# A change to a kernel

A Trainium2 kernel in raw Bass. Each change is traced through the code before it is run; then its result is given, and at the end why.

## The inputs

From the reference program:

~~~python
D_MODEL = 1024
BATCH = 1
SEQ = 128
DEPTH = 4
DEC_BATCH = 1
DEC_SEQ = 256
PAST_LEN = 128
GRID_W = 64
N_MIXERS = 4
N_LAYERS_POOL = (DEPTH + 3) // 4
N_LAYERS_SSD = (DEPTH + 2) // 4
N_LAYERS_CONV = (DEPTH + 1) // 4
N_LAYERS_ATTN = DEPTH // 4
N_MOD = 6
EPS = 1e-6
POOL_WINDOWS = (2, 4, 8, 16)
POOL_GROUP = D_MODEL // len(POOL_WINDOWS)
SSD_D_INNER = 2 * D_MODEL
SSD_HEAD_DIM = 64
SSD_HEADS = SSD_D_INNER // SSD_HEAD_DIM
SSD_GROUPS = 8
SSD_STATE = 128
SSD_CONV = 3
SSD_CHUNK = 128
SSD_GN = SSD_GROUPS * SSD_STATE
SSD_CONV_DIM = SSD_D_INNER + 2 * SSD_GN
SSD_IN_DIM = SSD_D_INNER + SSD_CONV_DIM + 2 * SSD_HEADS
CONF_KERNEL = 31
ATTN_HEADS = 8
ATTN_KV_HEADS = 2
ATTN_HEAD_DIM = 128
ROPE_THETA = 10000.0
Q_BLOCK = 128
FFN_DIM = 2816
FFN_CONV = 3
kernel_name = 'hybrid_diffusion_prefix_trunk_step'
~~~

The reference program's inputs, by name, type and shape:

~~~text
x_prompt: float32 [1, 128, 1024]
x_sample: float32 [1, 256, 1024]
state_ssd: float32 [1, 1, 2, 32, 64, 128]
cache_k: float32 [1, 1, 128, 2, 128]
cache_v: float32 [1, 1, 128, 2, 128]
c: float32 [1, 1024]
c_ctx: float32 [1024]
w_mod: float32 [4, 1024, 6144]
b_mod: float32 [4, 6144]
norm_g: float32 [4, 4, 1024]
pool_w: float32 [1, 4, 256, 256]
pool_scale: float32 [1, 1024]
ssd_w_in: float32 [1, 1024, 6208]
ssd_conv_w: float32 [1, 3, 4096]
ssd_conv_b: float32 [1, 4096]
ssd_dt_bias: float32 [1, 2, 32]
ssd_a_log: float32 [1, 2, 32]
ssd_d: float32 [1, 2, 32]
ssd_norm_g: float32 [1, 2048]
ssd_w_out: float32 [1, 2048, 1024]
conf_w_in: float32 [1, 1024, 2048]
conf_b_in: float32 [1, 2048]
conf_dw: float32 [1, 31, 1024]
conf_dw_b: float32 [1, 1024]
conf_ln_g: float32 [1, 1024]
conf_ln_b: float32 [1, 1024]
conf_w_out: float32 [1, 1024, 1024]
conf_b_out: float32 [1, 1024]
attn_w_qkv: float32 [1, 1024, 1536]
attn_q_g: float32 [1, 128]
attn_k_g: float32 [1, 128]
attn_w_o: float32 [1, 1024, 1024]
ffn_w_in: float32 [4, 1024, 5632]
ffn_dw: float32 [4, 3, 5632]
ffn_dw_b: float32 [4, 5632]
ffn_w_out: float32 [4, 2816, 1024]
~~~

## The kernel

This version passes the check below. Parts that the changes do not touch are left out, as marked.

~~~python
from contextlib import ExitStack
import numpy as np
import concourse.bass as bass
from concourse import mybir
F32 = mybir.dt.float32
F32R = mybir.dt.float32r
BF16 = mybir.dt.bfloat16
ALU = mybir.AluOpType
ACT = mybir.ActivationFunctionType
AX = mybir.AxisListType
P = 128
D = 1024
KD = D // P
# ... lines 14 to 27 left out
INNER = 2048
SSD_HEADS, HEAD = 32, 64
GROUPS, STATE = 8, 128
HPG = SSD_HEADS // GROUPS
GW = HPG * HEAD
KI = INNER // P
CONV_TILES = KI + 2 * GROUPS
# ... lines 35 to 41 stand in the diff
CGAP_AT = [REACH, 2 * REACH + 1 + CTX]
CONVOLVED = CGAP - TAPS31 + 1
CONV_DVE = 3
CONV_PE = KD - CONV_DVE
# ... lines 46 to 57 left out
C_DWB, C_LNG, C_LNB, C_ALL = (C_BIN + k * KD for k in (2, 3, 4, 5))
AH, AKV, AD = 8, 2, 128
REP = AH // AKV
PAST = 128
# ... lines 62 to 66 left out
A_COS, A_SIN, A_PERM, A_G, A_V, A_ALL = 0, LAT, 2 * LAT, 2 * LAT + AD, 2 * LAT + AD + 2, 2 * LAT + AD + 2 + AKV * AD
SLOTS = 4
# ... lines 69 to 99 left out
        s.n0, s.conv0 = n, conv
# ... lines 101 to 114 left out
    slot, uses, before, last, count = [], [], [], {}, {}
# ... lines 116 to 124 left out
def build_trunk(nc, a, out):
    lin, order, owner, dve_at = plan()
    phases, mod_slot, mod_uses, mod_before = mod_plan()
    chunks = len(owner)
    with ExitStack() as ctx:
        def sb(name, shape, dt=F32, stack=ctx):
            return stack.enter_context(nc.sbuf_tensor(name, shape, dt))
        def sem(name):
            return ctx.enter_context(nc.semaphore(name))
# ... lines 134 to 137 left out
        stage = sb("stage", [P, 2, KD, P])
        raw = sb("raw", [P, SLOTS, WIDE])
        w_hi = sb("w_hi", [P, SLOTS, WIDE], F32R)
        w_lo = sb("w_lo", [P, SLOTS, WIDE], F32R)
# ... lines 142 to 147 stand in the diff
        tri = sb("tri", [P, 2, P])
        modc = sb("modc", [P, 2, 6, 2, KD])
        coef = sb("coef", [P, 2, 4, 2, KD])
        gains = sb("gains", [P, DEPTH, 4, KD])
# ... lines 152 to 184 left out
        with ExitStack() as part:
            mod_y = []
            for i, count in enumerate((2, 3, 2)):
                with ExitStack() as under:
                    m = sb(f"mod_y{i}", [P, count, 2 * D], F32, under)
                mod_y += [(m, k) for k in range(count)]
                sb(f"mod_y_under{i}", [P, KI, COLS], F32, part)
        with ExitStack() as part:
            zt = sb("zt", [P, KI, COLS], F32, part)
# ... lines 194 to 202 stand in the diff
            y_lo = sb("y_lo", [P, KI, COLS], F32R, part)
        with ExitStack() as part:
            conf_tab = sb("conf_tab", [P, C_ALL], F32, part)
            linear_half = sb("linear_half", [P, HALF_SLOTS, COLS], F32, part)
# ... lines 207 to 230 left out
        g_hi, g_lo = g[:, :, 0, :], g[:, :, 1, :]
        flat_mod = mod_raw[:, :, :].rearrange("p s n -> p (s n)")
        flat_gb = gb[:, :, :].rearrange("p s n -> p (s n)")
        flat_wk = wk[:, :, :].rearrange("p s n -> p (s n)")
# ... lines 235 to 250 stand in the diff
        ln_sq = flat_wk[:, 0:4 * CONVOLVED].rearrange("p (s n) -> p s n", s=4)
        ln_std = flat_stage[:, 0:CONVOLVED]
        ln_inv = flat_stage[:, 512:512 + CONVOLVED]
        pair = [ctx.enter_context(nc.psum_tensor(f"pair{i}", [P, 1024], F32)) for i in range(4)]
        def bank(i):
            return pair[i // 2][:, i % 2 * 512:(i % 2 + 1) * 512]
# ... lines 257 to 270 left out
        w_loaded = [sem(f"w_loaded{i}") for i in range(SLOTS)]
# ... lines 272 to 314 left out
        z_dt = sem("z_dt")
        dt_pe = sem("dt_pe")
        dt_act = sem("dt_act")
        xbc_ready = sem("xbc_ready")
        s_turned = sem("s_turned")
        s_copied = sem("s_copied")
# ... lines 321 to 330 stand in the diff
        s_taken = sem("s_taken")
        s_y = sem("s_y")
        s_out = sem("s_out")
        state_loaded = [sem(f"state_loaded{i}") for i in range(2)]
# ... lines 335 to 408 left out
        def steps():
            for g in range(GROUPS):
                for c in range(3):
                    yield g, c, 3 * g + c, 2 * g + c - 1
# ... lines 413 to 418 stand in the diff
            return [(0, 1), (0,), (1,)][c]
        def units():
            for h in range(AH):
                for c in range(3):
# ... lines 423 to 442 left out
        class Chain:
            def __init__(self, engine, semaphore):
                self.engine, self.sem, self.n = engine, semaphore, 0
            def did(self, ins):
                ins.then_inc(self.sem, 1)
                self.n += 1
                return self.n
            def wait(self, n=None):
                self.engine.wait_ge(self.sem, self.n if n is None else n)
        @block.sync
        def _(sp):
# ... lines 454 to 460 left out
            def load_to(n):
                while done[0] < n:
                    m = done[0]
                    s = owner[m]
                    if m >= SLOTS:
                        sp.wait_ge(w_low_pool, m - SLOTS + 1)
                        sp.wait_ge(w_low_dve, dve_at[m - SLOTS])
                    sp.dma_start(raw[:, m % SLOTS, 0:s.width], a[s.name][m - s.n0]).then_inc(w_loaded[m % SLOTS], 16)
                    done[0] += 1
            def load_gate(t):
# ... lines 471 to 473 left out
                sp.dma_start(gb[:, :, :].rearrange("p s n -> p (s n)"),
                             rows_dram[2 + t:3 + t, :].broadcast_to([P, 2 * D])).then_inc(gb_loaded, 16)
# ... lines 476 to 482 left out
            sp.dma_start(rowc[:, :], a["pool_scale"].broadcast_to([P, D])).then_inc(loaded0, 16)
# ... lines 484 to 489 left out
            for r in range(2):
                sp.wait_ge(row_stored[r], 16)
                sp.dma_start(row0[:, r, :, :].rearrange("p s n -> p (s n)"),
                             rows_dram[r:r + 1, :].broadcast_to([P, 2 * D])).then_inc(row0_loaded, 16)
# ... lines 494 to 611 left out
        def _(pool):
            done = [0]
            def low_to(n):
                while done[0] < min(n, chunks):
                    m = done[0]
                    w = low_split(owner[m])
                    pool.wait_ge(w_rounded, m + 1)
                    pool.tensor_tensor(w_lo[:, m % SLOTS, 0:w], raw[:, m % SLOTS, 0:w],
                                       w_hi[:, m % SLOTS, 0:w].bitcast(F32), ALU.subtract).then_inc(w_low_pool, 1)
                    done[0] += 1
            def unit_low(t, c):
                e, cols = event(t, c), slice(AT[c], AT[c] + P)
                pool.wait_ge(h_hi_ready, e + 1)
                pool.tensor_tensor(h_lo[:, 0:4, cols], stage[:, e % 2, 0:4, :], h_hi[:, 0:4, cols].bitcast(F32),
                                   ALU.subtract).then_inc(h_lo_pool, 1)
# ... lines 627 to 633 left out
            pool.memset(ident[:, :], 0.0).then_inc(consts, 1)
# ... lines 635 to 638 left out
            pool.memset(tri[:, :, :], 1.0).then_inc(tri_init, 1)
            pool.memset(ones[:, :], 1.0).then_inc(consts, 1)
            pool.wait_ge(consts, 4)
            pool.wait_ge(tri_init, 1)
            for d in range(2):
                sign = -1 if d else 1
                pool.affine_select(out=tri[:, d, :], in_=tri[:, d, :], compare_op=ALU.is_ge, fill=0.0, base=0,
                                   pattern=[[sign, P]], channel_multiplier=-sign).then_inc(consts, 1)
# ... lines 647 to 653 stand in the diff
                        h0 = d * SSD_HEADS + g * HPG
                        ins = pool.tensor_tensor(x_end[:, d, :].rearrange("p (h q) -> p h q", h=HPG), xt,
# ... lines 656 to 668 stand in the diff
                            cs = c_scaled[v % 2][:, d, :].rearrange("p (h i) -> p h i", h=HPG)
                            c0 = AT[c]
                            pool.tensor_tensor(cs, cs, xbc[:, KI + GROUPS + g, c0:c0 + P].unsqueeze(1).broadcast_to(
                                [P, HPG, P]), ALU.mult).then_inc(s_cs, 1)
# ... lines 673 to 679 stand in the diff
                        pool.tensor_tensor(ssd_sum, ssd_sq[:, 0, :], ssd_sq[:, 1, :], ALU.add).then_inc(y_sq_added, 1)
# ... lines 681 to 686 stand in the diff
                pool.wait_ge(mod_used, end_pieces(3)[-1] + 1)
                end = 0
                for k, (_, w, _) in enumerate(STREAMS):
                    pool.memset(glu[:, :, end:CGAP_AT[k]], 0.0)
# ... lines 691 to 699 left out
            def rope_pool():
                n0 = lin["qk"].n0
                pool.wait_ge(attn_loaded, 32)
                for i, t in enumerate(QK_ORDER):
                    low_to(n0 + i + 5)
                    pool.wait_ge(qk_normed, i + 1)
                    to = q_turned[:, t, :] if t < AH else k_all[:, t - AH, PAST:]
                    pool.tensor_tensor(to, qkv[:, t, LAT0:LAT0 + LAT], attn_tab[:, A_COS:A_COS + LAT],
                                       ALU.mult).then_inc(qk_cos, 1)
            low_to(lin["pool"].n0 + 2)
            transition(0, lin["ffn_in0"].n0)
# ... lines 711 to 717 stand in the diff
                if l == 2:
                    conf_pool()
                    low_to(lin["conf_out"].n0 + KD)
                    transition(4, lin["ffn_in2"].n0)
                if l == 3:
                    rope_pool()
                    low_to(lin["attn_out"].n0 + KD)
# ... lines 725 to 729 left out
        def _(act):
            done = [0]
            def round_to(n):
                while done[0] < min(n, chunks):
                    m = done[0]
                    w = owner[m].width
                    act.wait_ge(w_loaded[m % SLOTS], 16 * (m // SLOTS + 1))
                    if m >= SLOTS:
                        act.wait_ge(w_used, m - SLOTS + 1)
                    act.activation(w_hi[:, m % SLOTS, 0:w], raw[:, m % SLOTS, 0:w], ACT.Copy).then_inc(w_rounded, 1)
                    done[0] += 1
            def root(i):
                act.wait_ge(ssq_ready, i + 1)
                act.activation(std[:, i:i + 1], ssq[:, i:i + 1], ACT.Sqrt, scale=1.0 / D,
                               bias=eps_col[:, 0:1]).then_inc(std_ready, 1)
# ... lines 745 to 765 left out
            def unit_stage(t, c):
# ... lines 767 to 774 left out
                for k in range(4):
                    ins = act.activation(stage[:, e % 2, k, :], pair[3][:, k * P:(k + 1) * P], ACT.Identity,
                                         scale=coef[:, l % 2, part, s, k:k + 1],
                                         bias=modc[:, l % 2, SHIFT1 if part else SHIFT0, s, k:k + 1])
                ins.then_inc(stage_act, 1)
            def unit_high(t, c):
# ... lines 781 to 783 left out
                act.activation(h_hi[:, :, cols], stage[:, e % 2, :, :], ACT.Copy).then_inc(h_hi_ready, 1)
# ... lines 785 to 800 left out
            def copy_row(r):
# ... lines 802 to 804 left out
                act.activation(grow[:, r % 2, :], ROW_BANK[0:16, 0:P], ACT.Copy).then_inc(row_copied, 1)
# ... lines 806 to 808 left out
            def ffn_in(l):
                s = lin[f"ffn_in{l}"]
                p0 = l * PAIRS
                for j in range(FFN_TILES):
                    c, pr = s.conv0 + j, j // 2
                    if j % 2 == 0 and j:
                        act.wait_ge(gate_ready, p0 + pr)
                        act.activation(g_hi[:, pr - 1, :], gate[:, (pr - 1) % 2, :], ACT.Copy).then_inc(g_hi_ready, 1)
                    act.wait_ge(w_used, s.n0 + j + 1)
                    act.activation(acc[:, j % 4, :], tile_bank(j)[:, 0:COLS], ACT.Identity, scale=taps[:, l, j, 1:2],
                                   bias=taps[:, l, j, 3:4]).then_inc(acc_ready, 1)
# ... lines 820 to 826 left out
                act.activation(g_hi[:, PAIRS - 1, :], gate[:, (PAIRS - 1) % 2, :], ACT.Copy).then_inc(g_hi_ready, 1)
            def ssd_conv():
                s = lin["ssd_conv"]
                for j in range(CONV_TILES):
                    act.wait_ge(w_used, s.n0 + j + 1)
                    act.activation(xbc[:, j, :], tile_bank(j)[:, 0:COLS], ACT.Identity, scale=ssd_taps[:, j, 1:2],
                                   bias=ssd_taps[:, j, 3:4]).then_inc(acc_ready, 1)
# ... lines 834 to 846 left out
            def dt_prepare():
                act.activation(rowc[:, 960:1024], dt_rows[:, 1, :], ACT.Exp).then_inc(dt_act, 1)
                act.wait_ge(w_used, lin["ssd_dt"].n0 + 1)
                act.activation(dt_columns, bank(7)[0:NDT, 0:COLS], ACT.Copy).then_inc(evac, 1)
                round_to(lin["ssd_dt"].n0 + 5)
                z_evac(0)
                act.wait_ge(z_dt, 3)
# ... lines 854 to 891 stand in the diff
                    act.wait_ge(yz_ready, m + 1)
                    if m >= 4:
                        act.wait_ge(y_sq_added, m - 4 if m > 4 else 1)
# ... lines 895 to 901 stand in the diff
            def conf_mix():
                s = lin["conf_in"]
                act.wait_ge(conf_loaded, 16)
                def conv_evac(k):
                    m = CONV_DVE + k
                    act.wait_ge(pe_tap, k + 1)
                    act.activation(convolved[:, m, :], bank(4 + k % 2)[:, 0:CONVOLVED], ACT.Identity,
                                   bias=conf_tab[:, C_DWB + m:C_DWB + m + 1]).then_inc(pe_conv, 1)
# ... lines 910 to 938 left out
                act.activation(ln_std, bank(7)[:, 0:CONVOLVED], ACT.Sqrt, scale=1.0 / D,
                               bias=eps_col[:, 0:1]).then_inc(ln_std_ready, 1)
                for m in range(KD + 1):
                    if m < KD:
                        act.wait_ge(ln_scaled, m + 1)
                        act.activation(convolved[:, m, :], convolved[:, m, :], ACT.Silu,
                                       scale=conf_tab[:, C_LNG + m:C_LNG + m + 1],
                                       bias=conf_tab[:, C_LNB + m:C_LNB + m + 1]).then_inc(mid_ready, 1)
# ... lines 947 to 952 left out
            def qk_mix():
                s = lin["qk"]
                for i in range(QK + 1):
# ... lines 956 to 965 left out
                    if i:
# ... lines 967 to 969 left out
                        act.activation(qk_std[:, (i - 1) % 2, :], bank(6 + (i - 1) % 2)[:, 0:COLS], ACT.Sqrt, scale=1.0 / AD,
                                       bias=eps_col[:, 0:1]).then_inc(qk_std_ready, 1)
# ... lines 972 to 979 left out
            def attn_act():
                for u in range(3 * AH + 3):
                    if u < 3 * AH:
# ... lines 983 to 987 left out
                        act.activation(prob[:, u % 2, 0:w], bank(u % 2)[:, 0:w], ACT.Exp, scale=SCALE,
                                       bias=neg_max[:, u % 2:u % 2 + 1], accum_out=row_sum[:, u % 2:u % 2 + 1]
# ... lines 990 to 1051 left out
        def _(vec):
            ch = Chain(vec, dve)
            done = [0]
            units_made = [0]
            def low_to(n):
                while done[0] < min(n, chunks):
                    m = done[0]
                    s = owner[m]
                    w0, w1 = low_split(s), s.width
                    if w0 < w1:
                        vec.wait_ge(w_rounded, m + 1)
                        vec.tensor_tensor(w_lo[:, m % SLOTS, w0:w1], raw[:, m % SLOTS, w0:w1],
                                          w_hi[:, m % SLOTS, w0:w1].bitcast(F32), ALU.subtract).then_inc(w_low_dve, 1)
                    done[0] += 1
# ... lines 1066 to 1100 left out
            def weigh(t, c):
                e, s = event(t, c), STREAM[c]
                to = wk[:, e % 2, :]
# ... lines 1104 to 1168 left out
            def ffn_in(l):
                s = lin[f"ffn_in{l}"]
                p0 = l * PAIRS
                for j in range(FFN_TILES):
# ... lines 1173 to 1175 left out
                    vec.scalar_tensor_tensor(out=acc[:, j % 4, 1:COLS], in0=b[:, 0:COLS - 1], scalar=taps[:, l, j, 0:1],
                                             in1=acc[:, j % 4, 1:COLS], op0=ALU.mult, op1=ALU.add).then_inc(tap_first, 1)
                    if j % 2 == 0 and j:
                        vec.wait_ge(g_hi_ready, p0 + pr)
                        vec.tensor_tensor(g_lo[:, pr - 1, :], gate[:, (pr - 1) % 2, :], g_hi[:, pr - 1, :].bitcast(F32),
                                          ALU.subtract).then_inc(g_lo_ready, 1)
                    vec.wait_ge(tap_first, c + 1)
                    vec.scalar_tensor_tensor(out=acc[:, j % 4, 0:COLS - 1], in0=b[:, 1:COLS], scalar=taps[:, l, j, 2:3],
                                             in1=acc[:, j % 4, 0:COLS - 1], op0=ALU.mult, op1=ALU.add).then_inc(conv_done, 1)
# ... lines 1185 to 1191 left out
                vec.tensor_tensor(g_lo[:, PAIRS - 1, :], gate[:, (PAIRS - 1) % 2, :], g_hi[:, PAIRS - 1, :].bitcast(F32),
                                  ALU.subtract).then_inc(g_lo_ready, 1)
            def ssd_conv():
                s = lin["ssd_conv"]
                for j in range(CONV_TILES):
# ... lines 1197 to 1199 left out
                    vec.scalar_tensor_tensor(out=xbc[:, j, 1:COLS], in0=b[:, 0:COLS - 1], scalar=ssd_taps[:, j, 0:1],
                                             in1=xbc[:, j, 1:COLS], op0=ALU.mult, op1=ALU.add).then_inc(tap_first, 1)
                    vec.wait_ge(tap_first, c + 1)
                    vec.scalar_tensor_tensor(out=xbc[:, j, 0:COLS - 1], in0=b[:, 1:COLS], scalar=ssd_taps[:, j, 2:3],
                                             in1=xbc[:, j, 0:COLS - 1], op0=ALU.mult, op1=ALU.add).then_inc(conv_done, 1)
                    low_to(s.n0 + j + 5)
                low_to(lin["ssd_z"].n0 + 4)
            def dt_prepare():
                n = [0]
                def link(ins):
                    n[0] += 1
                    ins.then_inc(z_dt, 1)
                    vec.wait_ge(z_dt, n[0])
                r, v, mag, e, q = (rowc[:, j * 192:(j + 1) * 192] for j in range(5))
                v3 = v.rearrange("p (c h) -> p c h", c=3)
                vec.wait_ge(dt_pe, 1)
# ... lines 1216 to 1219 left out
                vec.wait_ge(dt_act, 2)
                link(vec.tensor_scalar(r, e, 2.0, None, ALU.add))
                link(vec.reciprocal(r, r))
                link(vec.tensor_tensor(r, r, e, ALU.mult))
                link(vec.tensor_tensor(mag, r, r, ALU.mult))
                link(vec.tensor_scalar(q, mag, 1.0 / 15, None, ALU.mult))
                for k in (13, 11, 9, 7, 5, 3):
                    link(vec.scalar_tensor_tensor(out=q, in0=q, scalar=1.0 / k, in1=mag, op0=ALU.add, op1=ALU.mult))
                link(vec.scalar_tensor_tensor(out=q, in0=q, scalar=1.0, in1=r, op0=ALU.add, op1=ALU.mult))
# ... lines 1229 to 1249 stand in the diff
                ch.did(vec.tensor_tensor(skip, skip, ssd_cols[:, 1, :], ALU.add))
                ch.wait()
                def output(g, c, u):
                    vec.wait_ge(s_y, u + 1)
                    c0 = AT[c]
                    for t in range(2):
                        k = 2 * g + t
                        ins = vec.scalar_tensor_tensor(
                            out=xbc[:, k, c0:c0 + P], in0=xbc[:, k, c0:c0 + P], scalar=skip[:, k:k + 1],
                            in1=bank(4 + u % 2)[:, t * P:(t + 1) * P], op0=ALU.mult, op1=ALU.add)
                        if t:
                            ins.then_inc(s_out, 1)
                        else:
                            ch.did(ins)
                def take_state(g, c, u):
                    vec.wait_ge(s_state, u + 1)
                    if c == 0:
                        if g:
                            vec.wait_ge(state_stored, 16 * g)
                        vec.tensor_copy(state_new, bank(6).rearrange("p (d n) -> p d n", d=2)).then_inc(s_taken, 1)
                        return
                    d = c - 1
                    h0 = d * SSD_HEADS + g * HPG
                    if c == 1:
                        vec.wait_ge(state_loaded[g % 2], 16 * (g // 2 + 1))
                    if g:
                        vec.wait_ge(s_y, 3 * g)
                    n = ch.did(vec.tensor_tensor(
                        state1[:, d, :].rearrange("p (h q) -> p h q", h=HPG),
                        state0[:, g % 2, d, :].rearrange("p (h q) -> p h q", h=HPG),
                        full_decay[:, c, h0:h0 + HPG].unsqueeze(2).broadcast_to([P, HPG, HEAD]), ALU.mult))
                    ch.wait(n)
# ... lines 1282 to 1314 stand in the diff
                for step in ALL_STEPS[-SCAN_LAG:]:
                    output(*step[:3])
            def ssd_end():
                n0 = lin["ssd_out"].n0
                vec.wait_ge(s_out, 3 * GROUPS)
                vec.wait_ge(s_y, 3 * GROUPS)
                def y_low(m):
                    vec.wait_ge(y_hi_ready, m + 1)
                    vec.scalar_tensor_tensor(out=y_lo[:, m, :], in0=xbc[:, m, :], scalar=ssd_cols[:, 2, m:m + 1],
                                             in1=y_hi[:, m, :].bitcast(F32), op0=ALU.mult, op1=ALU.subtract
                                             ).then_inc(y_lo_ready, 1)
                for m in range(KI):
# ... lines 1327 to 1334 stand in the diff
                vec.wait_ge(conf_loaded, 16)
                ch.did(vec.tensor_tensor(ident4[:, :], ident[:, 0:LANES], ident[:, LANES:2 * LANES], ALU.add))
                for q in range(2, QUARTER):
                    ch.wait()
                    ch.did(vec.tensor_tensor(ident4[:, :], ident4[:, :], ident[:, q * LANES:(q + 1) * LANES], ALU.add))
                ch.wait()
# ... lines 1341 to 1348 left out
                for group in CONV_GROUPS:
                    size = len(group)
                    base = group[0] * TAPS31
                    for m in group:
                        vec.wait_ge(glu_ready, 1 + 2 * m + 2)
                        vec.tensor_scalar(convolved[:, m, :], glu[:, m, 0:CONVOLVED], conf_tab[:, m * TAPS31:m * TAPS31 + 1],
                                          conf_tab[:, C_DWB + m:C_DWB + m + 1], ALU.mult, ALU.add).then_inc(conf_tap, 1)
                    for k in range(1, TAPS31):
                        for m in group:
                            vec.wait_ge(conf_tap, base + size * (k - 1) + m - group[0] + 1)
                            vec.scalar_tensor_tensor(
                                out=convolved[:, m, :], in0=glu[:, m, k:k + CONVOLVED],
                                scalar=conf_tab[:, m * TAPS31 + k:m * TAPS31 + k + 1],
                                in1=convolved[:, m, :], op0=ALU.mult, op1=ALU.add).then_inc(conf_tap, 1)
                vec.wait_ge(ln_sum, 1)
                for m in range(KD):
                    vec.scalar_tensor_tensor(out=convolved[:, m, :], in0=bank(6)[:, 0:CONVOLVED], scalar=-1.0 / D,
                                             in1=convolved[:, m, :], op0=ALU.mult, op1=ALU.add).then_inc(ln_centred, 1)
# ... lines 1367 to 1383 left out
            def qk_mix():
                n0 = lin["qk"].n0
                vec.wait_ge(attn_loaded, 32)
                def rotate(i):
# ... lines 1388 to 1393 left out
                    to = q_turned[:, t, :] if t < AH else k_all[:, t - AH, PAST:]
                    vec.wait_ge(qk_cos, i + 1)
                    vec.wait_ge(qk_sin, i + 1)
                    vec.tensor_tensor(to, to, rot_sin[:, i % 2, :], ALU.add).then_inc(qk_turned, 1)
# ... lines 1398 to 1497 left out
        def _(ten):
# ... lines 1499 to 1501 left out
            def mod_piece(p):
# ... lines 1503 to 1507 left out
                to = mod_bank(i)
                for k in range(2):
                    for q in range(4):
                        ins = ten.matmul(to[32 * q:32 * q + 32, :], cond32[:, 2 * j + k, :], w[:, k, :, q, :],
                                         start=j == 0 and k == 0, stop=j == MOD_PIECES - 1 and k == 1,
                                         skip_group_check=True)
# ... lines 1514 to 1558 left out
            def out_part(hi, lo, k, n, c, first, last):
                cols = slice(AT[c], AT[c] + P)
                for half in range(2):
                    to = bank(2 * c + half)
# ... lines 1563 to 1611 left out
            def z_tiles(first, last):
                z = lin["ssd_z"]
                for m in range(first, last):
# ... lines 1615 to 1619 left out
                    tile(z_bank(m)[:, 0:COLS], z.n0 + m, P, slice(0, COLS)).then_inc(w_used, 1)
            def dt_prepare():
                dt = lin["ssd_dt"]
                chunk_ready(dt.n0)
                tile(bank(7)[0:NDT, 0:COLS], dt.n0, NDT, slice(0, COLS)).then_inc(w_used, 1)
                z_tiles(0, 1)
                ten.wait_ge(evac, EVAC_DT + 1)
                for c in range(3):
                    ins = ten.transpose(bank(6)[:, c * NDT:(c + 1) * NDT], dt_columns[:, AT[c]:AT[c] + P],
# ... lines 1629 to 1676 stand in the diff
                        ten.wait_ge(s_copied, u - 1)
                    b = bank(u % 2)
                    cols = slice(c0, c0 + P)
                    ten.transpose(b[:, 0:P], xbc[:, KI + g, cols], ident[:, :])
                    for t in range(2):
                        ten.transpose(b[:, (t + 1) * P:(t + 2) * P], xbc[:, 2 * g + t, cols], ident[:, :])
                    ten.matmul(b[:, 3 * P:], xbc[:, KI + g, cols], xbc[:, KI + GROUPS + g, cols],
                               start=True, stop=True).then_inc(s_turned, 1)
# ... lines 1685 to 1703 stand in the diff
                for j in range(CONV_TILES):
                    if j >= 4:
                        ten.wait_ge(conv_done, conv.conv0 + j - 3)
                    in_tile(conv, j, 1)
# ... lines 1708 to 1710 left out
                def ready(k):
                    ten.wait_ge(y_lo_ready, k + 1)
                    if k == KI - TAIL:
                        ten.wait_ge(y_sq_added, KI - 1)
                        for c in range(3):
                            ins = ten.matmul(bank(6)[:, c:c + 1], ssd_sum[:, AT[c]:AT[c] + P], ones[:, 0:1], start=True,
                                             stop=True, skip_group_check=True)
                        ins.then_inc(y_sum, 1)
# ... lines 1719 to 1725 stand in the diff
                in_start(3)
                def conv(k):
                    if k >= 2:
                        ten.wait_ge(pe_conv, k - 1)
# ... lines 1730 to 1769 left out
            def attn():
# ... lines 1771 to 1831 left out
                def values(h, c, u):
# ... lines 1833 to 1836 left out
                    if c:
                        rows = [attn_tab[:, A_V + kv.start:A_V + kv.stop], v_rows[:, 1, kv], v_rows[:, 2, kv]]
                    else:
                        rows = [v_rows[:, 0, kv]]
# ... lines 1841 to 1859 left out
            def pool_mix():
# ... lines 1861 to 1870 left out
                for k in range(KD):
# ... lines 1872 to 1874 left out
                    ten.matmul(bank(6 + k % 2)[:, 0:LAT0], h_rows[:, 0, ks], pool_m[:, g, 0:LAT0], start=True, stop=True,
                               skip_group_check=True)
# ... lines 1877 to 1886 left out
                for c in range(3):
# ... lines 1888 to 1892 left out
                    for g in range(4):
                        to = pair[c][:, g * 256:(g + 1) * 256]
# ... lines 1895 to 1943 left out
def lay_out(i):
# ... lines 1945 to 1968 left out
    halves = [t for p in range(KD) for t in (p, KD + p)]
# ... lines 1970 to 2016 left out
~~~

## The check

Each version is built for the chip and then run in the instruction-level simulator with its race detector on. The run must end, and the outputs must be finite and agree with the reference within bounds. A version can fail by a data race, a semaphore race, a deadlock, NaN or inf, wrong values, a read of memory that it has not written, or a refusal by the build. The simulator fills memory that was never written with NaN and refuses most reads of bytes that still belong to an earlier tile.

## Change 1, to the kernel above

~~~diff
--- before.py
+++ after.py
@@ -35,7 +35,10 @@
 NDT = 2 * SSD_HEADS
 SCAN_LAG = 2
 SCAN_SLOTS = SCAN_LAG + 1
-DT_DVE = 20
+DT_ADT = 18
+DT_DVE = DT_ADT + 2
+FAR = 2.0 ** 100
+DT_LEAST = 1e-37
 TAPS31 = 31
 REACH = TAPS31 // 2
 CGAP = REACH + CTX + REACH + 1 + LAT + REACH
@@ -142,6 +145,9 @@
         mod_raw = sb("mod_raw", [P, 2, 2 * D])
         gb = sb("gb", [P, 2, D])
         rowc = sb("rowc", [P, D])
+        with ExitStack() as part:
+            cum_rows = sb("cum_rows", [P, 3, P], F32R, part)
+            head_row = sb("head_row", [P, NDT], F32R, part)
         junk = sb("junk", [P, D], BF16)
         ident = sb("ident", [P, P])
         ones = sb("ones", [P, P])
@@ -194,9 +200,9 @@
             xbc = sb("xbc", [P, CONV_TILES, COLS], F32, part)
             state0 = sb("state0", [P, 2, 2, GW], F32, part)
             dtv = sb("dtv", [P, 3, NDT], F32, part)
-            adt = sb("adt", [P, 3, NDT], F32, part)
-            neg_cum = sb("neg_cum", [P, 3, NDT], F32, part)
-            back_cum = sb("back_cum", [P, 3, SSD_HEADS], F32, part)
+            shift = sb("shift", [P, 3, NDT], F32, part)
+            ident_r = sb("ident_r", [P, P], F32R, part)
+            outside = sb("outside", [P, 2, P], F32R, part)
         with ExitStack() as part:
             y_hi = sb("y_hi", [P, KI, COLS], F32R, part)
             sb("y_between", [P, KI, COLS], F32, part)
@@ -235,16 +241,17 @@
         flat_stage = stage[:, :, :, :].rearrange("p s k n -> p (s k n)")
         def by_dir(ap):
             return ap.rearrange("p (d n) -> p d n", d=2)
-        decay = [by_dir(flat_mod[:, k * 1024:(k + 1) * 1024]) for k in range(SCAN_SLOTS)]
+        decay = [flat_mod[:, k * 512:(k + 1) * 512] for k in range(SCAN_SLOTS)]
+        decay_back = [flat_mod[:, 1536 + k * 512:2048 + k * 512] for k in range(2)]
         c_scaled = [by_dir(flat_mod[:, 3072:4096]), by_dir(flat_gb[:, 1024:2048])]
-        turned = flat_gb[:, 0:1024].rearrange("p (u n) -> p u n", u=2)
-        x_dt = [by_dir(flat_wk[:, k * 512:(k + 1) * 512]) for k in range(SCAN_SLOTS)]
+        turned = [flat_gb[:, 0:512], flat_gb[:, 512:1024], flat_wk[:, 0:512]]
+        adt = flat_wk[:, 512:704].rearrange("p (c h) -> p c h", c=3)
+        log_dt = flat_wk[:, 704:896]
         x_end = by_dir(flat_wk[:, 1536:2048])
         state_new = by_dir(flat_stage[:, 0:512])
         to_end = flat_stage[:, 512:704].rearrange("p (c h) -> p c h", c=3)
         full_decay = flat_stage[:, 704:896].rearrange("p (c h) -> p c h", c=3)
         state1 = by_dir(flat_stage[:, 896:1408])
-        cb_mask = by_dir(flat_stage[:, 1408:1664])
         dt_columns = flat_stage[0:NDT, 1408:1408 + COLS]
         ssd_sq = flat_wk[:, 0:4 * COLS].rearrange("p (s n) -> p s n", s=4)
         ssd_sum = flat_stage[:, 0:COLS]
@@ -321,10 +328,10 @@
         s_cum = sem("s_cum")
         s_cexp = sem("s_cexp")
         s_seg = sem("s_seg")
-        s_seg_back = sem("s_seg_back")
+        s_sum = sem("s_sum")
+        s_rows = sem("s_rows")
         s_exp = sem("s_exp")
         s_w = sem("s_w")
-        s_xdt = sem("s_xdt")
         s_xend = sem("s_xend")
         s_cs = sem("s_cs")
         s_state = sem("s_state")
@@ -413,6 +420,8 @@
         ALL_STEPS = list(steps())
         def z_bank(m):
             return bank((2, 3, 7)[m % 3])
+        def seg_bank(u, d):
+            return bank((2, 3, 7)[(2 * u + d) % 3])
         def latent_step(v):
             return 3 * (v // 2) + 1 + v % 2
         def state_dirs(c):
@@ -647,7 +656,7 @@
             def scan_pool():
                 for g, c, u, v in steps():
                     pool.wait_ge(s_copied, u + 1)
-                    xt = turned[:, u % 2, P:P + GW].rearrange("p (h q) -> p h q", h=HPG)
+                    xt = turned[u % SCAN_SLOTS][:, P:P + GW].rearrange("p (h q) -> p h q", h=HPG)
                     if u:
                         pool.wait_ge(s_state, u)
                     for d in state_dirs(c):
@@ -656,13 +665,6 @@
                                                  to_end[:, c, h0:h0 + HPG].unsqueeze(2).broadcast_to([P, HPG, HEAD]),
                                                  ALU.mult)
                     ins.then_inc(s_xend, 1)
-                    if u >= SCAN_SLOTS:
-                        pool.wait_ge(s_y, u - SCAN_SLOTS + 1)
-                    for d in range(2):
-                        h0 = d * SSD_HEADS + g * HPG
-                        pool.tensor_tensor(x_dt[u % SCAN_SLOTS][:, d, :].rearrange("p (h q) -> p h q", h=HPG), xt,
-                                           dtv[:, c, h0:h0 + HPG].unsqueeze(2).broadcast_to([P, HPG, HEAD]),
-                                           ALU.mult).then_inc(s_xdt, 1)
                     if c:
                         for d in range(2):
                             pool.wait_ge(s_cexp, 2 * v + d + 1)
@@ -673,7 +675,7 @@
             def ssd_end():
                 n0 = lin["ssd_out"].n0
                 for m in range(KI):
-                    low_to(n0 + min(m + 3, KI))
+                    low_to(n0 + SLOTS + max(0, m - 6) // 2)
                     pool.wait_ge(y_sq_ready, m + 1)
                     if m == 1:
                         pool.wait_ge(state_stored, 16 * GROUPS)
@@ -681,6 +683,7 @@
                     elif m:
                         pool.wait_ge(y_sq_added, m - 1)
                         pool.tensor_tensor(ssd_sum, ssd_sum, ssd_sq[:, m % 4, :], ALU.add).then_inc(y_sq_added, 1)
+                low_to(n0 + KI)
             def conf_pool():
                 n0 = lin["conf_in"].n0
                 wait_out(pool, 3, 2)
@@ -711,7 +714,7 @@
             for l in range(DEPTH):
                 if l == 1:
                     low_to(lin["ssd_out"].n0 + SLOTS)
-                    pool.wait_ge(z_dt, DT_DVE)
+                    pool.wait_ge(dt_act, 5)
                     scan_pool()
                     ssd_end()
                     transition(2, lin["ffn_in1"].n0)
@@ -854,38 +857,31 @@
                 act.activation(rowc[:, 576:768], rowc[:, 384:576], ACT.Exp, scale=-1.0).then_inc(dt_act, 1)
                 for m in range(1, KI):
                     z_evac(m)
-                act.wait_ge(z_dt, DT_DVE - 1)
+                act.wait_ge(z_dt, DT_ADT + 1)
+                act.activation(log_dt, log_dt, ACT.Ln).then_inc(dt_act, 1)
+                act.wait_ge(z_dt, DT_DVE)
                 act.activation(to_end, to_end, ACT.Exp).then_inc(dt_act, 1)
                 act.activation(full_decay, full_decay, ACT.Exp).then_inc(dt_act, 1)
+                act.activation(cum_rows[:, :, :], bank(4)[:, 0:3 * P].rearrange("p (c i) -> p c i", c=3),
+                               ACT.Copy).then_inc(dt_act, 1)
             def scan_act():
                 for g, c, u, v in steps():
-                    act.wait_ge(s_turned, u + 1)
-                    if u >= 2:
-                        act.wait_ge(s_state, u - 1)
-                        act.wait_ge(s_xdt, 2 * (u - 1))
-                        act.wait_ge(s_w, 2 * (u - 2) + 2)
-                    act.activation(turned[:, u % 2, :], bank(u % 2), ACT.Copy).then_inc(s_copied, 1)
                     if c:
                         if v >= 2:
                             act.wait_ge(s_y, latent_step(v - 2) + 1)
                         for d in range(2):
                             act.wait_ge(s_cum, 2 * u + d + 1)
-                            act.activation(c_scaled[v % 2][:, d, :], bank(2 + d), ACT.Exp).then_inc(s_cexp, 1)
-                    if u >= SCAN_SLOTS:
-                        act.wait_ge(s_y, u - SCAN_SLOTS + 1)
-                    act.wait_ge(s_cum, 2 * u + 2)
-                    for h in range(HPG):
-                        hs = slice(h * P, (h + 1) * P)
-                        ins = act.activation(decay[u % SCAN_SLOTS][:, 1, hs], bank(3)[:, hs], ACT.Relu, scale=-1.0,
-                                             bias=back_cum[:, c, g * HPG + h:g * HPG + h + 1])
-                    ins.then_inc(s_seg_back, 1)
+                            act.activation(c_scaled[v % 2][:, d, :], seg_bank(u, d), ACT.Exp).then_inc(s_cexp, 1)
                     for d in range(2):
-                        if d:
-                            act.wait_ge(s_seg_back, u + 1)
-                        else:
-                            act.wait_ge(s_seg, u + 1)
-                        w = decay[u % SCAN_SLOTS][:, d, :]
-                        act.activation(w, w, ACT.Exp, scale=-1.0 if d else 1.0).then_inc(s_exp, 1)
+                        act.wait_ge(s_seg, 2 * u + d + 1)
+                        if d and u >= 2:
+                            act.wait_ge(s_sum, u - 1)
+                        to = decay_back[u % 2] if d else seg_bank(u, 0)
+                        for h in range(HPG):
+                            hs = slice(h * P, (h + 1) * P)
+                            col = d * SSD_HEADS + g * HPG + h
+                            ins = act.activation(to[:, hs], seg_bank(u, d)[:, hs], ACT.Exp, bias=shift[:, c, col:col + 1])
+                        ins.then_inc(s_exp, 1)
             def ssd_end():
                 n0 = lin["ssd_out"].n0
                 for m in range(KI):
@@ -895,7 +891,8 @@
                     act.activation(ssd_sq[:, m % 4, :], xbc[:, m, :], ACT.Square).then_inc(y_sq_ready, 1)
                     act.activation(y_hi[:, m, :], xbc[:, m, :], ACT.Identity, scale=ssd_cols[:, 2, m:m + 1]
                                    ).then_inc(y_hi_ready, 1)
-                    round_to(n0 + min(m + 3, KI))
+                    round_to(n0 + SLOTS + max(0, m - 6) // 2)
+                round_to(n0 + KI)
                 act.wait_ge(y_sum, 1)
                 act.activation(ssd_std[:, :], bank(6)[:, 0:3], ACT.Sqrt, scale=1.0 / INNER,
                                bias=eps_col[:, 0:1]).then_inc(ssd_std_ready, 1)
@@ -1229,21 +1226,31 @@
                 link(vec.tensor_scalar(v, v, 0.0, None, ALU.max))
                 flat_dt = dtv[:, :, :].rearrange("p c h -> p (c h)")
                 link(vec.scalar_tensor_tensor(out=flat_dt, in0=q, scalar=2.0, in1=v, op0=ALU.mult, op1=ALU.add))
-                link(vec.scalar_tensor_tensor(out=adt[:, :, :], in0=rowc[:, 960:1024].unsqueeze(1).broadcast_to([P, 3, NDT]),
+                link(vec.scalar_tensor_tensor(out=adt, in0=rowc[:, 960:1024].unsqueeze(1).broadcast_to([P, 3, NDT]),
                                               scalar=-1.0, in1=dtv[:, :, :], op0=ALU.mult, op1=ALU.mult))
-                assert n[0] == DT_DVE - 2
+                assert n[0] == DT_ADT
+                link(vec.tensor_scalar(log_dt, flat_dt, DT_LEAST, None, ALU.max))
+                halves = ident[:, :].rearrange("p (d r h) -> p d r h", d=2, r=2)
+                ch.did(vec.tensor_tensor(head_row[:, :].rearrange("p (d h) -> p d h", d=2), halves[:, :, 0, :],
+                                         halves[:, :, 1, :], ALU.add))
+                ch.did(vec.tensor_copy(ident_r[:, :], ident[:, :]))
+                ch.did(vec.tensor_scalar(outside[:, :, :], tri[:, :, :], 1.0, FAR, ALU.subtract, ALU.mult))
                 low_to(lin["ssd_z"].n0 + 6)
                 vec.wait_ge(dt_pe, 2)
                 cum = bank(5)[:, 0:192].rearrange("p (c h) -> p c h", c=3)
                 total = bank(5)[:, 192:384].rearrange("p (c h) -> p c h", c=3)
-                ch.did(vec.tensor_scalar(neg_cum[:, :, :], cum, -1.0, None, ALU.mult))
+                vec.wait_ge(dt_act, 3)
                 ch.did(vec.tensor_copy(full_decay, total))
-                ch.did(vec.tensor_copy(back_cum[:, :, :], cum[:, :, SSD_HEADS:]))
+                ch.did(vec.scalar_tensor_tensor(out=shift[:, :, :], in0=cum, scalar=-1.0,
+                                                in1=log_dt.rearrange("p (c h) -> p c h", c=3), op0=ALU.mult, op1=ALU.add))
                 ch.wait()
-                link(vec.tensor_tensor(to_end, full_decay, neg_cum[:, :, :], ALU.add))
+                link(vec.tensor_tensor(to_end, full_decay, shift[:, :, :], ALU.add))
                 low_to(lin["ssd_out"].n0 + SLOTS)
-                vec.wait_ge(dt_act, 4)
-                link(vec.tensor_tensor(to_end, to_end, dtv[:, :, :], ALU.mult))
+                vec.wait_ge(dt_act, 6)
+                for d in range(2):
+                    low_rows = slice((2 * d + 1) * SSD_HEADS, (2 * d + 2) * SSD_HEADS)
+                    vec.tensor_tensor(cum_rows[low_rows, :, :], bank(4)[low_rows, 0:3 * P].rearrange("p (c i) -> p c i", c=3),
+                                      cum_rows[low_rows, :, :].bitcast(F32), ALU.subtract).then_inc(s_rows, 1)
                 assert n[0] == DT_DVE
             def scan_dve():
                 skip = ssd_cols[:, 0, :]
@@ -1282,33 +1289,20 @@
                     vec.tensor_tensor(state1[:, d, :], state1[:, d, :], bank(6)[:, d * GW:(d + 1) * GW],
                                       ALU.add).then_inc(s_taken, 1)
                 for g, c, u, v in steps():
+                    vec.wait_ge(s_turned, u + 1)
+                    if u >= SCAN_SLOTS:
+                        vec.wait_ge(s_y, u - SCAN_SLOTS + 1)
+                    vec.tensor_copy(turned[u % SCAN_SLOTS], bank(u % 2)).then_inc(s_copied, 1)
                     if u:
                         take_state(*ALL_STEPS[u - 1][:3])
+                    vec.wait_ge(s_exp, 2 * u + 2)
+                    vec.tensor_tensor(seg_bank(u, 0), seg_bank(u, 0), decay_back[u % 2], ALU.add).then_inc(s_sum, 1)
+                    vec.wait_ge(s_sum, u + 1)
                     vec.wait_ge(s_copied, u + 1)
-                    if u:
-                        vec.wait_ge(s_w, 2 * u)
-                    for d in range(2):
-                        ch.did(vec.tensor_tensor(cb_mask[:, d, :], turned[:, u % 2, P + GW:], tri[:, d, :], ALU.mult))
-                    masks = ch.n
-                    if u >= SCAN_SLOTS:
-                        vec.wait_ge(s_y, u - SCAN_SLOTS + 1)
-                    vec.wait_ge(s_cum, 2 * u + 1)
-                    if c:
-                        vec.wait_ge(s_cexp, 2 * v + 1)
-                    for h in range(HPG):
-                        col = g * HPG + h
-                        ins = vec.tensor_scalar(decay[u % SCAN_SLOTS][:, 0, h * P:(h + 1) * P], bank(2)[:, h * P:(h + 1) * P],
-                                                neg_cum[:, c, col:col + 1], 0.0, ALU.add, ALU.min)
-                        if h == HPG - 1:
-                            ins.then_inc(s_seg, 1)
-                        else:
-                            ch.did(ins)
-                    ch.wait(masks)
-                    for d in range(2):
-                        vec.wait_ge(s_exp, 2 * u + d + 1)
-                        w = decay[u % SCAN_SLOTS][:, d, :].rearrange("p (h i) -> p h i", h=HPG)
-                        vec.tensor_tensor(w, w, cb_mask[:, d, :].unsqueeze(1).broadcast_to([P, HPG, P]),
-                                          ALU.mult).then_inc(s_w, 1)
+                    vec.tensor_tensor(decay[u % SCAN_SLOTS].rearrange("p (h i) -> p h i", h=HPG),
+                                      seg_bank(u, 0).rearrange("p (h i) -> p h i", h=HPG),
+                                      turned[u % SCAN_SLOTS][:, P + GW:].unsqueeze(1).broadcast_to([P, HPG, P]),
+                                      ALU.mult).then_inc(s_w, 1)
                     if u >= SCAN_LAG:
                         output(*ALL_STEPS[u - SCAN_LAG][:3])
                 take_state(*ALL_STEPS[-1][:3])
@@ -1327,8 +1321,9 @@
                     vec.tensor_tensor(xbc[:, m, :], xbc[:, m, :], zt[:, m, :], ALU.mult).then_inc(yz_ready, 1)
                     if m:
                         y_low(m - 1)
-                    low_to(n0 + min(m + 3, KI))
+                    low_to(n0 + SLOTS + max(0, m - 6) // 2)
                 y_low(KI - 1)
+                low_to(n0 + KI)
                 vec.wait_ge(ssd_std_ready, 1)
                 vec.reciprocal(ssd_inv[:, :], ssd_std[:, :]).then_inc(ssd_inv_ready, 1)
             def conf_mix():
@@ -1629,48 +1624,60 @@
                                         ident[0:NDT, 0:NDT])
                 ins.then_inc(dt_pe, 1)
                 z_tiles(1, 4)
-                ten.wait_ge(z_dt, DT_DVE - 2)
+                ten.wait_ge(z_dt, DT_ADT)
                 cum = bank(5)[:, 0:192].rearrange("p (c h) -> p c h", c=3)
                 for d in range(2):
                     hs = slice(d * SSD_HEADS, (d + 1) * SSD_HEADS)
                     ten.matmul(cum[:, :, hs], tri[:, d, :], adt[:, :, hs], start=True, stop=True, skip_group_check=True)
-                ten.matmul(bank(5)[:, 192:384], ones[:, :], adt[:, :, :].rearrange("p c h -> p (c h)"),
+                ten.matmul(bank(5)[:, 192:384], ones[:, :], adt.rearrange("p c h -> p (c h)"),
                            start=True, stop=True, skip_group_check=True).then_inc(dt_pe, 1)
+                for c in range(3):
+                    for d in range(2):
+                        hs = slice(d * SSD_HEADS, (d + 1) * SSD_HEADS)
+                        for rows in range(2 * d, 2 * d + 2):
+                            ins = ten.matmul(bank(4)[rows * SSD_HEADS:(rows + 1) * SSD_HEADS, c * P:(c + 1) * P],
+                                             adt[:, c, hs], tri[:, d, :], start=True, stop=True, skip_group_check=True)
+                ins.then_inc(dt_pe, 1)
                 z_tiles(4, KI)
                 ten.wait_ge(evac, EVAC_Z + KI)
             def scan_pe():
-                def output(g, c, u, v):
-                    if u >= 2:
-                        ten.wait_ge(s_out, u - 1)
-                    ten.wait_ge(s_w, 2 * u + 2)
-                    ten.wait_ge(s_xdt, 2 * u + 2)
-                    if c:
-                        ten.wait_ge(s_cs, 2 * v + 2)
-                        ten.wait_ge(s_taken, 3 * g + 3)
-                        ten.wait_ge(state_loaded[g % 2], 16 * (g // 2 + 1))
+                def output(g, c, u, v, heads):
+                    if heads[0] == 0:
+                        if u >= 2:
+                            ten.wait_ge(s_out, u - 1)
+                        ten.wait_ge(s_w, u + 1)
+                        ten.wait_ge(s_copied, u + 1)
+                        if c:
+                            ten.wait_ge(s_cs, 2 * v + 2)
+                            ten.wait_ge(s_taken, 3 * g + 3)
+                            ten.wait_ge(state_loaded[g % 2], 16 * (g // 2 + 1))
                     b = bank(4 + u % 2)
-                    for h in range(HPG):
+                    for h in heads:
                         o = b[HEAD * (h % 2):HEAD * (h % 2 + 1), h // 2 * P:(h // 2 + 1) * P]
                         hs, ws = slice(h * HEAD, (h + 1) * HEAD), slice(h * P, (h + 1) * P)
-                        terms = [(x_dt[u % SCAN_SLOTS][:, d, hs], decay[u % SCAN_SLOTS][:, d, ws]) for d in range(2)]
+                        terms = [(turned[u % SCAN_SLOTS][:, P + h * HEAD:P + (h + 1) * HEAD], decay[u % SCAN_SLOTS][:, ws])]
                         if c:
                             for d in range(2):
                                 st = state0[:, g % 2, d, hs] if d == c - 1 else state1[:, d, hs]
                                 terms.append((st, c_scaled[v % 2][:, d, ws]))
                         for n, (lhs, rhs) in enumerate(terms):
                             ins = ten.matmul(o, lhs, rhs, start=n == 0, stop=n == len(terms) - 1)
-                    ins.then_inc(s_y, 1)
+                    if heads[-1] == HPG - 1:
+                        ins.then_inc(s_y, 1)
+                def outside_of(u, d):
+                    ten.matmul(seg_bank(u, d), ident_r[:, :], outside[:, d, :].unsqueeze(1).broadcast_to([P, HPG, P]),
+                               start=False, stop=True, skip_group_check=True).then_inc(s_seg, 1)
                 def states(c, u):
                     ten.wait_ge(s_copied, u + 1)
                     ten.wait_ge(s_xend, u + 1)
                     if u:
                         ten.wait_ge(s_taken, u)
                     for d in state_dirs(c):
-                        ins = ten.matmul(bank(6)[:, d * GW:(d + 1) * GW], turned[:, u % 2, 0:P], x_end[:, d, :],
+                        ins = ten.matmul(bank(6)[:, d * GW:(d + 1) * GW], turned[u % SCAN_SLOTS][:, 0:P], x_end[:, d, :],
                                          start=True, stop=True, skip_group_check=True)
                     ins.then_inc(s_state, 1)
                 ten.wait_ge(xbc_ready, CONV_TILES)
-                ten.wait_ge(z_dt, DT_DVE)
+                ten.wait_ge(s_rows, 2)
                 for g, c, u, v in steps():
                     c0 = AT[c]
                     if u >= 2:
@@ -1685,19 +1692,25 @@
                     if u:
                         states((u - 1) % 3, u - 1)
                     for d in range(2):
-                        if u:
-                            ten.wait_ge((s_seg, s_seg_back)[d], u)
+                        i = 2 * u + d - 3
+                        if i >= 0:
+                            ten.wait_ge(s_exp if i % 2 else s_w, i + 1 if i % 2 else i // 2 + 1)
                         for h in range(HPG):
                             col = d * SSD_HEADS + g * HPG + h
-                            ins = ten.matmul(bank(2 + d)[:, h * P:(h + 1) * P],
-                                             adt[:, c, col:col + 1].broadcast_to([P, P]), tri[:, d, :],
-                                             start=True, stop=True, skip_group_check=True)
+                            ins = ten.matmul(seg_bank(u, d)[:, h * P:(h + 1) * P], head_row[:, col:col + 1].broadcast_to([P, P]),
+                                             cum_rows[:, c, :], start=True, stop=False, skip_group_check=True)
                         ins.then_inc(s_cum, 1)
-                    if u >= SCAN_LAG:
-                        output(*ALL_STEPS[u - SCAN_LAG])
+                        if not c:
+                            outside_of(u, d)
+                    for d in range(2):
+                        if u >= SCAN_LAG:
+                            output(*ALL_STEPS[u - SCAN_LAG], range(2 * d, 2 * d + 2))
+                        if c:
+                            ten.wait_ge(s_cexp, 2 * v + d + 1)
+                            outside_of(u, d)
                 states(2, 3 * GROUPS - 1)
                 for step in ALL_STEPS[-SCAN_LAG:]:
-                    output(*step)
+                    output(*step, range(HPG))
             def ssd():
                 conv = lin["ssd_conv"]
                 in_start(1)
@@ -1719,7 +1732,7 @@
                 def free(c):
                     ten.wait_ge(s_out, 3 * GROUPS)
                     ten.wait_ge(s_taken, 3 * GROUPS)
-                    ten.wait_ge(s_exp, 6 * GROUPS)
+                    ten.wait_ge(s_w, 3 * GROUPS)
                 out_product(sums, 2, y_hi, y_lo, ready, free)
             def conf():
                 s = lin["conf_in"]
~~~

### Trace

1. Hunks in the diff's order.
 - Constants: `DT_ADT = 18`, `DT_DVE = 20`, `FAR`, `DT_LEAST`.
 - Allocation: `cum_rows` and `head_row` (F32R) sit in a closed stack in front of `junk`; `shift`, `ident_r`, `outside` replace `adt`, `neg_cum`, `back_cum`.
 - Views: three 512-wide `decay`, two `decay_back`, three `turned`, with `adt` and `log_dt` in `flat_wk`; `x_dt` and `cb_mask` go.
 - Semaphores: `s_sum` and `s_rows` come; `s_seg_back` and `s_xdt` go. `seg_bank` rotates banks 2, 3, 7.
 - Pool: `x_dt` is dropped, and the wait is now `dt_act` 5.
 - Activation: Ln, `cum_rows` copy, biased Exp from PSUM.
 - Vector: `head_row`, `outside`, `shift`, low rows, the `turned` copy, a sum in PSUM, one product.
 - Tensor: bank 4 cumulative rows, head-row matmuls, `outside_of`, split outputs.
 - `ssd_end`: slower weight schedule; `free` waits `s_w`.

2. Space. `cum_rows` is 1536 B and `head_row` 256 B, 1792 B in total, under the 2048 B of `junk` that reuses them. Three [P,3,64] tables (or smaller) give way to 768 + 512 + 1024 B. Growth is small. The uses of `junk` are left out; whether one falls inside the scan is not visible.

3. Counts in dt preparation. The assert puts `adt` at `z_dt` 18; `log_dt` is 19 and `to_end` is 20, which meets `assert n[0] == DT_DVE`. `dt_act`: the vector engine's wait for 2 precedes the rest, then Ln 3, `to_end` 4, `full_decay` 5, `cum_rows` 6. Vector waits 3 before reading `log_dt` and 6 before the low rows; Pool waits 5 before reading `to_end`. The counts close.

4. Can `vec.wait_ge(dt_act, 3)` hang? Activation issues Ln only after `for m in range(1, KI): z_evac(m)`, so all 16 z tiles must be done. Vector has by then run only `low_to(lin["ssd_z"].n0 + 6)`; its `low_to(lin["ssd_out"].n0 + SLOTS)` now stands behind the wait. If z chunks have a vector share (`w0 < w1`), tile 6 never gets its low part and three engines wait in a ring. If `low_split` gives z wholly to Pool, nothing is missing, since Pool runs `low_to(lin["ssd_out"].n0 + SLOTS)` first. `low_split` is left out, so this stays open.

5. Are the cumulative rows laid out as `head_row` expects? Bank 4 rows 32r..32r+31, with r = 0,1 for d=0 and r = 2,3 for d=1, hold cum for 32 heads. Activation rounds all of them; Vector replaces quadrants 1 and 3 by the remainder. `head_row` column 32d+h has ones at partitions 64d+h and 64d+32+h. High and low of the same head are summed, so each head matmul gives cum[i] on every partition. Start partitions 32 and 96 are quadrant starts, with one PSUM input. `s_rows` 2 orders the tensor reads. This closes.

6. Rotation of banks 2, 3, 7. Trips: u=0 uses 2, 3; u=1 uses 7, 2; u=2 uses 3, 7. For u=1, d=1, i=0: wait `s_w` 1, the product that last reads bank 2. For u=2, d=0, i=1: wait `s_exp` 2, the Exp that reads bank 3. At u=23, d=1, i=44: `s_w` 23. Each releases exactly the last reader. The z tiles are gone by `evac` EVAC_Z+KI.

7. SBUF reuse. `turned[u % 3]` is rewritten at u=3 after `s_y` 1; output 0 follows `states(0)`, which waited `s_xend` 1, so Pool's read is done too. `decay[0]` has the same wait. `decay_back[0]` at u=2 waits `s_sum` 1. `ssd_sq` overlaps `turned[2]`, but `yz_ready` follows `s_y` 24. These close.

8. Order of waits at a middle trip, u=4 (g=1, c=1). The tensor engine turns 4, makes state 3, waits `s_exp` 6 and `s_w` 4, writes both segments, then output(2) waits `s_taken` 3. Vector takes state 2 in trip 3, before that trip's `s_exp` wait, so no ring forms. `outside_of` waits `s_cexp`, which needs only `s_cum` and an older `s_y`. The last trips run the same way. The scan itself does not hang.

9. What does the accumulation leave in a segment bank? Per direction the code issues four matmuls, `seg_bank(u, d)[:, h * P:(h + 1) * P]` with `start=True, stop=False`, all on 128 partitions of one 2 KiB bank. Then `outside_of` writes all 512 columns with `start=False`. The Trainium skill's page "PSUM — Partial Sum Buffer" states that a starting matmul clears the written bits over the whole bank in the quadrants it touches, whichever columns it writes. It keeps the data, and a later matmul without the flag overwrites where the bit is clear.

10. By hand for u=0, d=0, bank 2. h=0 sets bits on 0..127. h=1 clears the bank and sets 128..255. h=2 clears and sets 256..383. h=3 clears and sets 384..511. `outside_of` then adds on 384..511 only; on 0..383 it overwrites cum[i] with `outside`: 0 where `tri` is 1, and -2^100 where it is 0. Heads 0, 1 and 2 of every group lose cum. `stop=False` does not keep the bits, and `skip_group_check=True` asks only that the groups not be checked.

11. Does a later line restore cum? Exp takes `bias=shift[...]`, that is -cum[j] + log dt[j]. Inside the triangle the weight becomes dt[j]·exp(-cum[j]) instead of dt[j]·exp(cum[i]-cum[j]). Nothing restores it; the sum, product and `output` use it directly. The earlier kernel wrote each head with a single complete matmul and read it, so the bits did not matter there. `c_scaled` is taken before `outside_of` and remains right. The same loss happens for d=1 and in all 24 steps.

12. Finite or not? cum is negative, so exp(-cum[j]) grows, and overflow needs -cum + log dt above about 88. The ranges of the decay and dt inputs are not printed. Infinity is possible but cannot be established; a gross error in three heads of four is established.

13. `ssd_end`. At m=8 Activation rounds chunk n0+4, needing chunk n0 used, which needs `y_lo` 1, already made. At m=15 the bound is n0+8, needing chunk n0+3. The rest follows the loop in all three engines, after y has been made. `free` needs `s_w` 24, later than the last Exp. This closes.

14. Weighing. The certain fault is the bank-wide clearing of written bits under four starts followed by one accumulating matmul. The hang of step 4 would come earlier, but it depends on the unseen `low_split`. Overflow to inf depends on unseen input ranges. The forecast is finite but wrong values.

Verdict before the run: it gives wrong values (chance of passing: 22 in 100).

### Result

The version deadlocked.

~~~text
DeadlockException: Deadlock detected!
simulate(): machine quiescent with 54 timeline(s) still parked — deadlock:
  core 0 I-13055: parked on SemWait { wait: SyncWait { sync_type: semaphore, id: 112, ant_name: Some("w_low_dve"), wait_mode: sem_ge_imm, wait_value: Some(108), wait_reg: None }, receive_overhead_ns: 29 }
  core 0 I-13
~~~

## Trying a fix

Step 4 found the likely ring: the printed timeline wants `w_low_dve` 108, while Vector waits at `dt_act` 3 before its z shares; the message is cut. Moving only those shares forward suffices. The patch also cures the loss of steps 9 to 11.

~~~diff
--- before.py
+++ after.py
@@ -1240,4 +1240,5 @@
                 cum = bank(5)[:, 0:192].rearrange("p (c h) -> p c h", c=3)
                 total = bank(5)[:, 192:384].rearrange("p (c h) -> p c h", c=3)
+                low_to(lin["ssd_z"].n0 + KI)
                 vec.wait_ge(dt_act, 3)
                 ch.did(vec.tensor_copy(full_decay, total))
@@ -1665,7 +1666,15 @@
                     if heads[-1] == HPG - 1:
                         ins.then_inc(s_y, 1)
-                def outside_of(u, d):
+                def heads_of(g, c, u, d, alone):
+                    for h in range(HPG):
+                        col = d * SSD_HEADS + g * HPG + h
+                        ins = ten.matmul(seg_bank(u, d)[:, h * P:(h + 1) * P], head_row[:, col:col + 1].broadcast_to([P, P]),
+                                         cum_rows[:, c, :], start=alone, stop=alone or h == HPG - 1,
+                                         skip_group_check=True)
+                    return ins
+                def outside_of(g, c, u, d):
                     ten.matmul(seg_bank(u, d), ident_r[:, :], outside[:, d, :].unsqueeze(1).broadcast_to([P, HPG, P]),
-                               start=False, stop=True, skip_group_check=True).then_inc(s_seg, 1)
+                               start=True, stop=False, skip_group_check=True)
+                    heads_of(g, c, u, d, False).then_inc(s_seg, 1)
                 def states(c, u):
                     ten.wait_ge(s_copied, u + 1)
@@ -1696,11 +1705,7 @@
                         if i >= 0:
                             ten.wait_ge(s_exp if i % 2 else s_w, i + 1 if i % 2 else i // 2 + 1)
-                        for h in range(HPG):
-                            col = d * SSD_HEADS + g * HPG + h
-                            ins = ten.matmul(seg_bank(u, d)[:, h * P:(h + 1) * P], head_row[:, col:col + 1].broadcast_to([P, P]),
-                                             cum_rows[:, c, :], start=True, stop=False, skip_group_check=True)
-                        ins.then_inc(s_cum, 1)
+                        heads_of(g, c, u, d, True).then_inc(s_cum, 1)
                         if not c:
-                            outside_of(u, d)
+                            outside_of(g, c, u, d)
                     for d in range(2):
                         if u >= SCAN_LAG:
@@ -1708,5 +1713,5 @@
                         if c:
                             ten.wait_ge(s_cexp, 2 * v + d + 1)
-                            outside_of(u, d)
+                            outside_of(g, c, u, d)
                 states(2, 3 * GROUPS - 1)
                 for step in ALL_STEPS[-SCAN_LAG:]:
~~~

Vector now supplies every z share before it waits for Ln, so the z tiles can finish. One `outside` matmul opens the whole bank and four head matmuls add to it, so no later start clears a sum; the Exp for `c_scaled` still reads plain sums. Counts and space stay. Hidden uses of `junk` over `cum_rows`, and unseen rounding lines in `z_evac`, remain the main risks. Chance of passing: 72 in 100.

The patched version passed the check.

The pass confirms that supplying the z shares before `vec.wait_ge(dt_act, 3)` ends the ring. It cures the hang in the simulator; it was not run on a chip. That `w_low_dve` 108 means a z share rested on left-out lines. The passing run does not test the PSUM hunks alone. They add four head matmuls per segment. Instead of the added `low_to`, Activation could issue Ln between z evacuations, before any that needs the later shares.

## Why change 1 failed

The rule comes from the code: each engine issues its own stream in order, so a wait must not stand before work that its increment needs. Before the change, Vector's waits between its z shares, such as the one for `dt_act` 2, needed none of the later shares, and `low_to(lin["ssd_out"].n0 + SLOTS)` stood before its wait for `dt_act` 4. A chip would hang too (not run), since no increment could arrive.

The second fault follows the PSUM page of the Trainium skill: a start clears the written bits of the whole bank in its quadrants. In the patched version only the `outside` matmul starts the final group, and the heads add to it.

The trace in hindsight. Step 4 found the ring and then left it open: "`low_split` is left out, so this stays open". Step 14 ranked it below the values fault for that reason. The printed code points to a vector share: Vector calls `low_to(lin["ssd_z"].n0 + 4)` and `low_to(lin["ssd_z"].n0 + 6)`, calls that do nothing for z chunks unless `w0 < w1`. Pool's larger bound does not replace them. A hang in dt preparation also comes before any output is compared.

Steps 9 to 11 describe a real fault by the PSUM page, and the patched version does not have it; no run shown has that fault without the hang, so its wrong values were not seen. Step 5 left one order unexamined: the `cum_rows` copy has no wait for `dt_pe` 3. The z tiles issued after the bank 4 matmuls likely order it through `z_evac`, whose waits are not printed. The patched version leaves that copy as it was and passed the race detector.

To carry over. When a change adds a wait between two batches of work that one engine prepares for another, list which items are prepared before it, and check that the awaited increment needs none of the later ones. Calls such as `low_to` on that engine are a strong sign that it owns a share.
